# A change to a kernel

A Trainium2 kernel in raw Bass. Each change is traced through the code before it is run; then its result is given, and at the end why.

## The inputs

From the reference program:

~~~python
D_MODEL = 1024
BATCH = 1
SEQ = 512
DEPTH = 1
HEAD_DIM = D_MODEL // 16
N_FOX_HEADS = 4
N_DIL_HEADS = 4
N_CONV_GROUPS = 4
N_POOL_GROUPS = 4
D_FOX = N_FOX_HEADS * HEAD_DIM
D_DIL = N_DIL_HEADS * HEAD_DIM
D_CONV = N_CONV_GROUPS * HEAD_DIM
D_POOL = N_POOL_GROUPS * HEAD_DIM
D_MIX = D_FOX + D_DIL + D_CONV + D_POOL
POOL_GROUP = D_POOL // N_POOL_GROUPS
IN_SIZES = (D_FOX, D_FOX, D_FOX, D_DIL, D_DIL, D_DIL, D_CONV, D_CONV, D_CONV, D_POOL, N_FOX_HEADS)
D_IN = sum(IN_SIZES)
Q_BLOCK = 128
DILATION_PATTERNS = ((128, 1), (512, 4), (2048, 16))
CONV_WIDTH = 3
POOL_WINDOWS = (2, 4, 8, 16)
N_EXPERTS = 16
N_EXPERT_GROUPS = 4
EXPERTS_PER_GROUP = N_EXPERTS // N_EXPERT_GROUPS
TOP_K = 2
D_EXPERT = D_MODEL // 2
ALPHA = (2 * DEPTH) ** 0.25
BETA = (8 * DEPTH) ** -0.25
LN_EPS = 1e-5
kernel_name = 'hybrid_fox_dilated_conv_pool_grouped_moe'
_drawn_inputs = setup_inputs
def setup_inputs(seed: int = 0) -> dict:
    key = jax.random.key(seed)
    ks = jax.random.split(key, 17)
    f32 = jnp.float32
    nrm = lambda k, shape: jax.random.normal(k, shape, f32)
    return {
        'x': nrm(ks[0], (BATCH, SEQ, D_MODEL)),
        'w_in': nrm(ks[1], (DEPTH, D_MODEL, D_IN)) * D_MODEL ** -0.5,
        'b_f': 2.0 + 0.1 * nrm(ks[2], (DEPTH, N_FOX_HEADS)),
        'conv_w': nrm(ks[3], (DEPTH, CONV_WIDTH, D_CONV)) * CONV_WIDTH ** -0.5,
        'pool_w': nrm(ks[4], (DEPTH, N_POOL_GROUPS, POOL_GROUP, POOL_GROUP)) * POOL_GROUP ** -0.5,
        'pool_scale': 1.0 + 0.02 * nrm(ks[5], (DEPTH, D_POOL)),
        'w_o': nrm(ks[6], (DEPTH, D_MIX, D_MODEL)) * (D_MIX ** -0.5 * BETA),
        'ln1_g': 1.0 + 0.02 * nrm(ks[7], (DEPTH, D_MODEL)),
        'ln1_b': 0.02 * nrm(ks[8], (DEPTH, D_MODEL)),
        'w_router': nrm(ks[9], (D_MODEL, N_EXPERTS)) * D_MODEL ** -0.5,
        'router_bias': 0.01 * nrm(ks[10], (N_EXPERTS,)),
        'w_gate': nrm(ks[11], (DEPTH, N_EXPERTS, D_MODEL, D_EXPERT)) * D_MODEL ** -0.5,
        'w_up': nrm(ks[12], (DEPTH, N_EXPERTS, D_MODEL, D_EXPERT)) * D_MODEL ** -0.5,
        'w_down': nrm(ks[13], (DEPTH, N_EXPERTS, D_EXPERT, D_MODEL)) * (D_EXPERT ** -0.5 * BETA),
        'ln2_g': 1.0 + 0.02 * nrm(ks[14], (DEPTH, D_MODEL)),
        'ln2_b': 0.02 * nrm(ks[15], (DEPTH, D_MODEL)),
    }
def setup_inputs(seed=0):
    import zlib
    import numpy as np
    out = dict(_drawn_inputs(seed))
    spreads = {}
    factors = {'b_f': 26.32, 'pool_scale': 4.196, 'ln2_g': 8.275, 'ln2_b': 8.237}
    for name, (base, spread) in spreads.items():
        noise = np.random.default_rng([zlib.crc32(name.encode()), seed]).standard_normal(out[name].shape)
        drawn = base * np.exp(spread * noise) if base else spread * noise
        out[name] = __import__('jax').numpy.asarray(drawn.astype(out[name].dtype))
    for name, factor in factors.items():
        out[name] = (out[name] * factor).astype(out[name].dtype)
    return out
~~~

## The kernel

This version passes the check below. Parts that the changes do not touch are left out, as marked.

~~~python
from contextlib import ExitStack
import numpy as np
import concourse.bass as bass
from concourse import mybir
F32 = mybir.dt.float32
F32R = mybir.dt.float32r
BF16 = mybir.dt.bfloat16
I32 = mybir.dt.int32
U32 = mybir.dt.uint32
ALU = mybir.AluOpType
ACT = mybir.ActivationFunctionType
AX = mybir.AxisListType
P = 128
S = 512
D = 1024
NT = S // P
NC = D // P
HD = D // 16
GW = 4 * HD
NH = 8
E = 16
EG = 4
F = D // 2
NF = F // P
CAP = 96
# ... lines 26 to 32 left out
EPS = 1e-5
NEG = -1e30
OFF = [P * (i * (i + 1) // 2) for i in range(NT)]
PROBS = P * (NT * (NT + 1) // 2)
# ... lines 37 to 42 left out
UNITS = UNITS0 + [u for f in FILL for u in f] + [("pool", 0), ("pool", 1)]
# ... lines 44 to 49 left out
def unit_count(n):
    return sum(unit_engine(m) == unit_engine(n) for m in range(n + 1))
def unit_no(u):
    return NX + UNITS.index(u)
PIECES = [u for u in UNITS if u[0] != "pool"]
NPIECE = 4
MIX_ORDER = [0, 1, 2, 4, 5, 6, 7, 3]
def last_unit_of(k):
    name = PIECES[k][0]
    return unit_no((name, 1)) if name in ("fv", "dv") else unit_no(PIECES[k])
def piece_of(ap, k):
    name, half = PIECES[k]
# ... lines 62 to 67 left out
C_LOW = C_POOL + 34
C_ROW = C_LOW + 16
C_TOK = C_ROW + 2 * E
NCONST = C_TOK + 1 + NT
# ... lines 72 to 82 left out
        for half in range(2):
# ... lines 84 to 93 left out
    return c, selectors, np.broadcast_to(np.arange(EROWS, dtype=np.float32), (P, EROWS)).copy()
def build(nc, x, w_in, b_f, conv_w, pool_w, pool_scale, w_o, ln1_g, ln1_b, w_router, router_bias,
          w_gate, w_up, w_down, ln2_g, ln2_b, consts, selectors, slot_numbers, out):
    x1_rows = nc.dram_tensor("x1_rows", [S, D], F32, kind="Internal").ap()
# ... lines 98 to 106 left out
    x1_rows_v = x1_rows.rearrange("(t p) d -> t p d", p=P)
    with ExitStack() as ctx:
        start = {}
        def sb(name, shape, dt=F32):
            region = ctx.enter_context(nc.sbuf_tensor(name, shape, dt))
            start[name] = nc.sbuf_base - 4 * int(np.prod(shape[1:]))
            return region
        def rounded(name, region, first, n):
            return nc.alloc_sbuf_tensor_at(name, [P, n], F32R, offset=start[region] + 4 * first)
        def sem(name):
            return ctx.enter_context(nc.semaphore(name))
        WREG = NC * F
# ... lines 119 to 121 left out
        heads_region = sb("heads_region", [P, NH * S])
        v_region = sb("v_region", [P, 2 * NT * GW])
        probs_region = sb("probs_region", [P, 4 * PROBS])
# ... lines 125 to 128 left out
        cst = sb("cst", [P, NCONST])
        small = sb("small", [P, 1492])
        gate_w = [wbuf[:, 3 * b * WREG:(3 * b + 1) * WREG].rearrange("p (c n) -> p c n", c=NC) for b in range(2)]
# ... lines 132 to 138 left out
        o_w = wbuf[:, 3 * WREG:5 * WREG].rearrange("p (c n) -> p c n", c=NC)
# ... lines 140 to 159 left out
        mix_H = rounded("mix_H", "heads_region", 0, NC * S)[:, :].rearrange("p (c s) -> p c s", c=NC)
        mix_L = rounded("mix_L", "mix_region", 0, NC * S)[:, :].rearrange("p (c s) -> p c s", c=NC)
        o_L = low_w[:, 3 * WREG:5 * WREG].rearrange("p (c n) -> p c n", c=NC)
        o_H0 = rounded("o_H0", "wbuf", 5 * WREG, WREG)
        o_H1 = [rounded(f"o_H1_{c}", *place, 512) for c, place in enumerate(
            [("local_region", 512 * c) for c in range(4)]
# ... lines 166 to 171 stand in the diff
        y_sb = mix_region[:, 0:D]
        slots = cbc_region[:, 0:CAP]
        onehot = [cbc_region[:, CAP + b * 2 * CAP:CAP + (b + 1) * 2 * CAP].bitcast(BF16)
                  .rearrange("p (t s) -> p t s", t=NT) for b in range(2)]
        act_g = local_region[:, 2 * NC * CAP:2 * NC * CAP + F]
# ... lines 177 to 184 stand in the diff
        first_gate_L = [down_H[k].rearrange("p (c n) -> p c n", c=2) for k in range(4)]
        xL = [rounded(f"xL{b}", *place, NC * CAP)[:, :].rearrange("p (c s) -> p c s", c=NC)
              for b, place in enumerate([("osb_region", 0), ("cst", C_TRI)])]
        hL = rounded("hL", "cst", C_TRI + NC * CAP, NF * CAP)
        gate_L = [low_w[:, 3 * b * WREG:(3 * b + 1) * WREG].rearrange("p (c n) -> p c n", c=NC) for b in range(2)]
        up_L = [low_w[:, (3 * b + 1) * WREG:(3 * b + 2) * WREG].rearrange("p (c n) -> p c n", c=NC)
# ... lines 191 to 229 left out
        devsq = piece(NT)
        lnv = piece(NT)
        r0 = piece(NT)
        nwt = piece(4)
        rstd = piece(NT)
        nmr = piece(NT)
        sg = piece(64)
        sel = piece(64)
        rank = piece(64)
        inpair = piece(64)
        chosen = piece(64)
        first = piece(64)
        tmp64 = piece(64)
        posm = piece(64)
        gscore = piece(16)
        grank = piece(16)
        gates = piece(2 * NT)
        gsum = piece(NT)
        yrow_f = piece(2 * NT)
        yrow = piece(2 * NT).bitcast(U32)
# ... lines 250 to 259 left out
        bank = [ctx.enter_context(nc.psum_tensor(f"bank{b}", [P, 512], F32)) for b in range(8)]
# ... lines 261 to 267 left out
        g_bank, u_bank, xg_bank, y_bank, idx_bank, h_bank = bank[0], bank[1], bank[2:4], bank[4:6], bank[6], bank[7]
# ... lines 269 to 271 left out
        poolw_in, ln1_in, ln2_in, slots_in, wo_in = (sem("poolw_in"), sem("ln1_in"), sem("ln2_in"), sem("slots_in"),
                                                     sem("wo_in"))
        block_in = [sem(f"block_in_{b}") for b in BLOCKS]
        gate_in = [sem(f"gate_in{b}") for b in range(2)]
# ... lines 276 to 279 left out
        unit_full, unit_act, unit_dve = sem("unit_full"), sem("unit_act"), sem("unit_dve")
# ... lines 281 to 288 left out
        wo_full, wo_free = sem("wo_full"), sem("wo_free")
        mean_ready, rsq_ready, x1p_ready = sem("mean_ready"), sem("rsq_ready"), sem("x1p_ready")
        x1_out = [sem(f"x1_out{t}") for t in range(NT)]
        mix_high, mix_low, o_high, o_low = sem("mix_high"), sem("mix_low"), sem("o_high"), sem("o_low")
        x1t_full, x1t_act = sem("x1t_full"), sem("x1t_act")
        logit_full, esig_ready, chosen_ready, count_full = (sem("logit_full"), sem("esig_ready"),
                                                            sem("chosen_ready"), sem("count_full"))
        tok_ready, yrow_ready, most_ready, ax_ready, ax_last = (sem("tok_ready"), sem("yrow_ready"), sem("most_ready"),
                                                                sem("ax_ready"), sem("ax_last"))
        onehot_ready, idx_full, idx_ready = sem("onehot_ready"), sem("idx_full"), sem("idx_ready")
        rows_in = [sem(f"rows_in{b}") for b in range(2)]
        xg_full, xh_ready, xl_ready = sem("xg_full"), sem("xh_ready"), sem("xl_ready")
        gate_high, gate_low, up_high, up_low, up_low_last, down_high, down_low = (
            sem("gate_high"), sem("gate_low"), sem("up_high"), sem("up_low"), sem("up_low_last"), sem("down_high"),
# ... lines 303 to 308 stand in the diff
                                                "u_full", "h", "y_full", "y", "out", "gate_in", "up_in", "down_in",
                                                "dve", "slots")}
# ... lines 311 to 318 left out
        gathers_begun = sem("gathers_begun")
        def unit_emptied(eng, n):
            eng.wait_ge(unit_act if unit_engine(n) == "act" else unit_dve, unit_count(n))
# ... lines 322 to 327 left out
        def more_chunks(eng, body, after=None):
# ... lines 329 to 339 left out
        def _(sp):
# ... lines 341 to 373 left out
            sp.dma_start(o_w, w_o_v).then_inc(wo_in, 16)
            sp.wait_ge(pool_ready, 2)
            sp.dma_start(ln_gb[:, 0, :], ln1_g.broadcast_to([P, D])).then_inc(ln1_in, 16)
            sp.dma_start(ln_gb[:, 1, :], ln1_b.broadcast_to([P, D])).then_inc(ln1_in, 16)
# ... lines 378 to 380 left out
            sp.dma_start(gate_w[0].rearrange("p c n -> p (c n)"), w_gate_v[0]).then_inc(gate_in[0], 16)
            sp.dma_start(up_w[0].rearrange("p c n -> p (c n)"), w_up_v[0]).then_inc(up_in[0], 16)
            sp.dma_start(down_w[0], w_down_v[0]).then_inc(down_in[0], 16)
            sp.wait_ge(wo_full, 1)
            sp.dma_start(slots, slot_numbers[:, 0:CAP]).then_inc(slots_in, 16)
            sp.wait_ge(wo_full, NT)
# ... lines 387 to 395 stand in the diff
                sp.wait_ge(x1_out[t], 16)
# ... lines 397 to 407 stand in the diff
            sp.dma_start(ln_gb[:, 1, :], ln2_b.broadcast_to([P, D])).then_inc(ln2_in, 16)
# ... lines 409 to 415 stand in the diff
                    sp.wait_ge(g_full, e + 2)
                    sp.dma_start(gate_w[1 - b].rearrange("p c n -> p (c n)"),
                                 w_gate_v[bass.ds(e + 3, 1)].rearrange("e p n -> p (e n)"))\
                        .then_inc(gate_in[1 - b], 16)
# ... lines 420 to 426 left out
            def more(e, j, n):
                sp.dma_start(slots, slot_numbers[:, bass.ds(j * CAP, CAP)]).then_inc(m_step["slots"], 16)
                sp.dma_start(gate_w[0].rearrange("p c n -> p (c n)"),
                             w_gate_v[bass.ds(e, 1)].rearrange("e p n -> p (e n)")).then_inc(m_step["gate_in"], 16)
# ... lines 431 to 437 left out
            sp.wait_ge(y_out, 16 * (E + 1))
            more_chunks(sp, more, lambda: sp.wait_ge(m_step["out"], 16 * E * (CHUNKS - 1)))
# ... lines 440 to 451 left out
        def _(pe):
# ... lines 453 to 476 left out
            def project(u):
# ... lines 478 to 481 left out
                if name in ("fv", "dv"):
# ... lines 483 to 486 left out
                    for j in range(2):
                        t = 2 * half + j
                        tile = o[:, j * GW:(j + 1) * GW]
                        for c in range(NC):
                            high = in_H(k + c // 4)[:, c % 4, :]
# ... lines 492 to 575 left out
            def turn_pair(m):
                pe.wait_ge(head_dve, 2 * m + 2)
                if m:
                    pe.wait_ge(pair_act, m)
                else:
                    pe.wait_ge(cum_act, 6)
                for t in range(NT):
                    mm = nc.tensor.transpose(misc_bank[:, t * P:(t + 1) * P], osb[m % 2][:, t, :], ident)
                mm.then_inc(pair_full, 1)
            for h in range(NH):
# ... lines 586 to 593 left out
                if h and h % 2 == 0:
                    turn_pair(h // 2 - 1)
            pe.wait_ge(poolw_in, 64)
            for c in range(2):
                pe.wait_ge(pool_ready, c + 1)
                o = start_unit(unit_no(("pool", c)))
# ... lines 600 to 618 stand in the diff
                        nc.tensor.matmul(bank[t][:, :], part[:, c, t * P:(t + 1) * P], o_H[half][c],
                                         start=(k == 0 and part is mix_H), stop=False)
                pe.wait_ge(o_low, 4 * half + 4)
                for k, c in enumerate(MIX_ORDER):
                    mm = nc.tensor.matmul(bank[t][:, :], mix_H[:, c, t * P:(t + 1) * P],
                                          o_L[:, c, half * 512:(half + 1) * 512], start=False, stop=(k == NC - 1))
                mm.then_inc(wo_full, 1)
            def turn_x1(t):
                for half in range(2):
# ... lines 628 to 632 left out
                    mm.then_inc(x1t_full, 1)
# ... lines 634 to 682 left out
            def times_high(o, b, w, high_ready, e):
                for c in range(NC):
                    if c % 2 == 0:
                        pe.wait_ge(high_ready, e * 4 + c // 2 + 1)
                    nc.tensor.matmul(o[0:CAP, :], xH[b][:, c, :], w[:, c, :], start=(c == 0), stop=False)
                    nc.tensor.matmul(o[0:CAP, :], xL[b][:, c, :], w[:, c, :], start=False, stop=False)
            def times_low(o, b, w, c, stop=False):
                return nc.tensor.matmul(o[0:CAP, :], xH[b][:, c, :], w, start=False, stop=stop)
# ... lines 691 to 707 left out
            pe.wait_ge(rows_in[0], 16)
# ... lines 709 to 712 left out
            for c in range(NC):
                pe.wait_ge(gate_low, c // 2 + 1)
                mm = times_low(g_bank, 0, first_gate_L[c // 2][:, c % 2, :], c, c == NC - 1)
            mm.then_inc(g_full, 1)
            find_rows(2, 0)
            def expert(e, i, b, ahead):
# ... lines 719 to 731 stand in the diff
                if ahead >= 1:
                    pe.wait_ge(xh_ready, e + 2)
                    pe.wait_ge(xl_ready, e + 2)
                    times_high(g_bank, 1 - b, gate_H, gate_high, e + 1)
                pe.wait_ge(h_ready, e + 1)
                turn_h().then_inc(turned_h, 1)
                if ahead >= 1:
                    for c in range(NC):
                        if c % 2 == 0:
                            pe.wait_ge(gate_low, e * 4 + c // 2 + 5)
# ... lines 742 to 776 left out
        def _(dve):
            steps = [0]
            def done(ins):
                steps[0] += 1
                ins.then_inc(dve_step, 1)
                dve.wait_ge(dve_step, steps[0])
# ... lines 783 to 849 left out
            def empty_turned(h):
                for i in range(3):
                    dve.wait_ge(turn_full, NT * h + i + 1)
                    if h >= 2:
                        dve.wait_ge(head_full, h - 1)
                    nc.vector.tensor_copy(probsT[h % 2][:, OFF[i]:OFF[i + 1]],
                                          turn_bank[i % 2][:, 0:(i + 1) * P]).then_inc(turn_dve, 1)
            def convolve(u):
# ... lines 858 to 860 left out
                if name == "ch":
# ... lines 862 to 867 left out
                    dve.wait_ge(unit_dve, unit_count(n))
# ... lines 869 to 889 left out
            def split_mix(c):
                dve.wait_ge(mix_high, MIX_ORDER.index(c) + 1)
                nc.vector.tensor_tensor(mix_L[:, c, :], mixT[:, c, :], mix_H[:, c, :].bitcast(F32),
                                        ALU.subtract).then_inc(mix_low, 1)
            def split_out(half, k):
                cols = slice(half * 512, (half + 1) * 512)
                dve.wait_ge(o_high, 4 * half + k + 1)
                for c in (2 * k, 2 * k + 1):
# ... lines 898 to 922 stand in the diff
                cols = slice(half * 512, (half + 1) * 512)
                dve.wait_ge(wo_full, NT * half + t + 1)
                dve.wait_ge(x_in[t], 32)
                nc.vector.scalar_tensor_tensor(out=x_sb[:, t, cols], in0=x_sb[:, t, cols], scalar=ALPHA,
                                               in1=bank[t][:, :], op0=ALU.mult, op1=ALU.add,
                                               accum_out=rowsum[:, 2 * t + half:2 * t + half + 1])\
                    .then_inc(wo_free, 1)
            def first_norm(t):
                dve.wait_ge(wo_free, NT + t + 1)
                nc.vector.tensor_scalar(nmean[:, t:t + 1], rowsum[:, 2 * t:2 * t + 1], rowsum[:, 2 * t + 1:2 * t + 2],
                                        -1.0 / D, ALU.add, ALU.mult).then_inc(mean_ready, 1)
# ... lines 934 to 941 left out
                for half in range(2):
                    c = slice(4 * half, 4 * half + 4)
                    nc.vector.scalar_tensor_tensor(out=x1p(t, half), in0=contraction_order(tmp)[:, c, :],
                                                   scalar=rstd[:, t:t + 1],
                                                   in1=contraction_order(ln_gb[:, 1, :])[:, c, :],
                                                   op0=ALU.mult, op1=ALU.add).then_inc(x1p_ready, 1)
# ... lines 948 to 968 left out
            def by_group(ap):
                return ap.rearrange("p (g e) -> p g e", e=4)
# ... lines 971 to 981 left out
            best = grank.unsqueeze(2).broadcast_to([P, 16, 4])
# ... lines 983 to 992 left out
            def number_rows(e, b):
                dve.wait_ge(idx_full, e + 1)
                nc.vector.tensor_copy(idx[b][0:CAP, :], idx_bank[0:CAP, 0:1]).then_inc(idx_ready, 1)
            def split_gates(e, b):
                for k in range(4):
                    c = slice(2 * k, 2 * k + 2)
                    dve.wait_ge(gate_high, e * 4 + k + 1)
                    nc.vector.tensor_tensor(gate_L[b][:, c, :], gate_w[b][:, c, :], gate_H[:, c, :].bitcast(F32),
                                            ALU.subtract).then_inc(gate_low, 1)
            def split_ups(e, b):
                for k in range(3):
                    c = slice(2 * k, 2 * k + 2)
                    dve.wait_ge(up_high, e * 4 + k + 1)
                    nc.vector.tensor_tensor(up_L[b][:, c, :], up_w[b][:, c, :], up_H[:, c, :].bitcast(F32),
                                            ALU.subtract).then_inc(up_low, 1)
            def split_rows(e, b):
                dve.wait_ge(xh_ready, e + 1)
                for k in range(2):
                    c = slice(4 * k, 4 * k + 4)
                    ins = nc.vector.tensor_tensor(xL[b][:, c, :], xg_bank[k][:, 0:4 * CAP]
                                                  .rearrange("p (c s) -> p c s", c=4),
                                                  xH[b][:, c, :].bitcast(F32), ALU.subtract)
# ... lines 1015 to 1017 left out
                mark_slots(b, onehot[b]).then_inc(onehot_ready, 1)
            for b in range(2):
# ... lines 1020 to 1034 stand in the diff
                nc.vector.tensor_scalar(g, g, 1.0, None, ALU.add).then_inc(step, 1)
                dve.wait_ge(step, n + 1)
                nc.vector.reciprocal(g, g).then_inc(step, 1)
                dve.wait_ge(step, n + 2)
                return nc.vector.tensor_tensor(g, src, g, ALU.mult)
# ... lines 1040 to 1044 left out
            def expert(e, i, b, ahead):
# ... lines 1046 to 1051 left out
                dve.wait_ge(u_full, e + 1)
                dve.wait_ge(silu_ready, e + 1)
                nc.vector.tensor_tensor(gates_silu, u_bank[0:CAP, :], gates_silu, ALU.mult).then_inc(h_ready, 1)
# ... lines 1055 to 1057 left out
                nc.vector.tensor_tensor(hL[:, :], h_bank[:, 0:NF * CAP], hH[:, :].bitcast(F32), ALU.subtract)\
                    .then_inc(hl_ready, 1)
                if ahead >= 1:
                    split_ups(e + 1, 1 - b)
# ... lines 1062 to 1090 stand in the diff
                dve.wait_ge(m_step["idx_full"], n)
                nc.vector.tensor_copy(idx[0][0:CAP, :], idx_bank[0:CAP, 0:1]).then_inc(m_step["idx"], 1)
                dve.wait_ge(m_step["xg_full"], n)
# ... lines 1094 to 1099 left out
                dve.wait_ge(m_step["u_full"], n)
                dve.wait_ge(m_step["dve"], n * 3)
                nc.vector.tensor_tensor(more_hT, u_bank[:, 0:NF * CAP], more_g, ALU.mult).then_inc(m_step["h"], 1)
# ... lines 1103 to 1106 left out
            dve.wait_ge(y_out, 16 * (E + 1))
            more_chunks(dve, more)
            def add_rows(t):
# ... lines 1110 to 1116 left out
                nc.vector.tensor_scalar(nmean[:, t:t + 1], rowsum[:, t:t + 1], -1.0 / D, None,
                                        ALU.mult).then_inc(fin_mean, 1)
# ... lines 1119 to 1149 left out
        def _(act):
            nc.scalar.preload_act_table_set("natural_log_exp_and_others")
            steps = [0]
            def done(ins):
                steps[0] += 1
                ins.then_inc(act_step, 1)
                act.wait_ge(act_step, steps[0])
# ... lines 1157 to 1172 left out
            def empty_unit(u):
                name, half = u
                n = unit_no(u)
                src = unit_bank[n % 2][:, :]
                act.wait_ge(unit_full, n + 1)
                if name in ("fq", "dq"):
                    ins = nc.scalar.mul(qkT[:, 4 * "fd".index(name[0]) + half, :], src, HD ** -0.5)
                elif name in ("fk", "dk"):
                    ins = nc.scalar.copy(qkT[:, 4 * "fd".index(name[0]) + 2 + half, :], src)
                elif name == "cc":
                    if half:
                        unit_emptied(act, unit_no(("cb", 0)))
                    ins = nc.scalar.copy(conv_c, src)
                elif name == "pu":
                    act.wait_ge(pads_ready, 1)
                    ins = nc.scalar.copy(pool_u[half][:, 16:528], src)
                else:
                    act.wait_ge(chan_in, 16 * 8)
                    ins = nc.scalar.mul(mixT[:, 6 + half, :], src, pool_s[:, half:half + 1])
                ins.then_inc(unit_act, 1)
# ... lines 1193 to 1217 left out
            def split_mix(c):
                if c in (4, 5):
                    unit_emptied(act, unit_no(("cb", c - 4)))
                act.wait_ge(pair_act, 3)
                nc.scalar.copy(mix_H[:, c, :], mixT[:, c, :]).then_inc(mix_high, 1)
            def split_out(half, k):
                for c in (2 * k, 2 * k + 1):
                    ins = nc.scalar.copy(o_H[half][c], o_w[:, c, half * 512:(half + 1) * 512])
                ins.then_inc(o_high, 1)
            for h in range(NH):
# ... lines 1228 to 1236 left out
                for k in range(2 * NPIECE + 2 * h, min(2 * NPIECE + 2 * h + 2, len(PIECES))):
                    split_high(k)
                for u in FILL[h]:
# ... lines 1240 to 1247 stand in the diff
                nc.scalar.copy(probsT[h % 2][:, OFF[3]:OFF[3] + NT * P], turn_bank[1][:, :]).then_inc(turn_act, 1)
                if h and h % 2 == 0:
# ... lines 1250 to 1263 stand in the diff
                split_out(1, k)
            def rsqrt(t, src, junk, signal):
                done(nc.scalar.activation(junk, src, ACT.Square, bias=nmean[:, t:t + 1],
                                          accum_out=devsq[:, t:t + 1]))
                done(nc.scalar.activation(lnv[:, t:t + 1], devsq[:, t:t + 1], ACT.Ln, bias=eps, scale=1.0 / D))
                nc.scalar.activation(r0[:, t:t + 1], lnv[:, t:t + 1], ACT.Exp, scale=-0.5).then_inc(signal, 1)
            def empty_x1(t):
                for half in range(2):
# ... lines 1272 to 1282 stand in the diff
                                    x1p(NT - 1, half), ALPHA)
# ... lines 1284 to 1294 stand in the diff
                    ins = nc.scalar.copy(xH[b][:, 4 * k:4 * k + 4, :], xg_bank[k][:, 0:4 * CAP]
                                         .rearrange("p (c s) -> p c s", c=4))
                ins.then_inc(xh_ready, 1)
# ... lines 1298 to 1304 stand in the diff
            def expert(e, i, b, ahead):
                if ahead >= 1:
                    split_rows(e + 1, 1 - b)
                    split_quarters(e + 1, gate_in[1 - b], i * 16 + 16 * (b + 1), gate_w[1 - b], gate_H, gate_high)
                act.wait_ge(down_in[b], i * 16 + 16)
                for c in range(NF):
                    nc.scalar.copy(down_H[c], down_w[b][:, c, :]).then_inc(down_high, 1)
                act.wait_ge(turned_h, e + 1)
                nc.scalar.copy(hH[:, :], h_bank[:, 0:NF * CAP]).then_inc(hh_ready, 1)
# ... lines 1314 to 1334 left out
        def _(pool):
            steps = [0]
            def done(ins):
                steps[0] += 1
                ins.then_inc(pool_step, 1)
                pool.wait_ge(pool_step, steps[0])
# ... lines 1341 to 1362 left out
            low, high = slice(0, 64), slice(64, P)
            for c in range(2):
                pool.wait_ge(unit_act, unit_count(unit_no(("pu", c))))
# ... lines 1366 to 1382 left out
            def wait_apart(signal, value):
                pool.wait_ge(signal, value)
                pool.sem_inc(gathers_begun, 1)
# ... lines 1386 to 1388 left out
            for t in range(NT - 1):
                pool.wait_ge(x1p_ready, 2 * t + 2)
                for half in range(2):
# ... lines 1392 to 1397 stand in the diff
                pool.wait_ge(idx_ready, b + 1)
                gather(xg[b][0:CAP, :], x1_rows, idx[b][0:CAP, :], rows_in[b])
            pool.wait_ge(idx_ready, 3)
            pool.wait_ge(xg_full, 1)
            gather(xg[0][0:CAP, :], x1_rows, idx[0][0:CAP, :], rows_in[0])
            def split_last_ups(e, b):
                c = slice(NC - 2, NC)
                pool.wait_ge(up_high, e * 4 + 4)
                nc.gpsimd.tensor_tensor(up_L[b][:, c, :], up_w[b][:, c, :], up_H[:, c, :].bitcast(F32),
                                        ALU.subtract).then_inc(up_low_last, 1)
            split_last_ups(0, 0)
            def expert(e, i, b, ahead):
                for c in range(NF):
                    if c == 2 and ahead >= 3:
                        wait_apart(idx_ready, e + 4)
# ... lines 1413 to 1415 left out
                    nc.gpsimd.tensor_tensor(down_L[b][:, c, :], down_w[b][:, c, :], down_H[c].bitcast(F32),
                                            ALU.subtract).then_inc(down_low, 1)
# ... lines 1418 to 1424 left out
            pool.wait_ge(y_out, 16 * (E + 1))
            peak_rows = more_chunks(pool, more)
            pool.wait_ge(yrow_ready, 1)
# ... lines 1428 to 1455 left out
~~~

## The check

Each version is built for the chip and then run in the instruction-level simulator with its race detector on. The run must end, and the outputs must be finite and agree with the reference within bounds. A version can fail by a data race, a semaphore race, a deadlock, NaN or inf, wrong values, a read of memory that it has not written, or a refusal by the build. The simulator fills memory that was never written with NaN and refuses most reads of bytes that still belong to an earlier tile. The race detector takes semaphore waits and drains, with what follows from them, as order. Queue order serves between TensorE's matmuls and transposes, except in the row-tile case below; on another engine it does not order a compute instruction's write after an earlier compute instruction's read, whatever the distance. It also counts as data races, when nothing orders them, two engines on one PSUM bank and 32-partition quadrant, reads included; two matmuls from different row tiles of one tiling mode into one bank and quadrant; and two Pool instructions in which different Q7 cores both read or both write the same 16 partitions, the cores being counted from each operand's start partition. A wait on an engine's compute instruction covers its earlier compute instructions. Most reads of SBUF or PSUM bytes last written under another tensor's name are refused, padding included.

## Change 1, to the kernel above

~~~diff
--- before.py
+++ after.py
@@ -166,6 +166,8 @@
             + [("cst", C_TRI), ("cst", C_TRI + 512), ("cbc_region", 512), ("probs_region", WREG)])]
         o_H = [[o_H0[:, 512 * c:512 * (c + 1)] for c in range(NC)], [w[:, :] for w in o_H1]]
         def x1p(t, half):
+            if t == NT - 1:
+                return v_region[:, 512 * half:512 * (half + 1)].rearrange("p (c q) -> p c q", c=4)
             return o_w[:, 2 * t + half, 0:512].rearrange("p (c q) -> p c q", c=4)
         x1T = probs_region[:, 0:NC * S].rearrange("p (c s) -> p c s", c=NC)
         xg = [v_region[:, b * D:(b + 1) * D] for b in range(2)]
@@ -177,8 +179,8 @@
         xH = [rounded(f"xH{b}", "local_region", b * NC * CAP, NC * CAP)[:, :].rearrange("p (c s) -> p c s", c=NC)
               for b in range(2)]
         hH = rounded("hH", "cbc_region", 5 * CAP, NF * CAP)
-        gate_H = rounded("gate_H", "probs_region", 0, WREG)[:, :].rearrange("p (c n) -> p c n", c=NC)
-        up_H = rounded("up_H", "heads_region", 0, WREG)[:, :].rearrange("p (c n) -> p c n", c=NC)
+        gate_H = rounded("gate_H", "heads_region", 0, WREG)[:, :].rearrange("p (c n) -> p c n", c=NC)
+        up_H = rounded("up_H", "probs_region", 0, WREG)[:, :].rearrange("p (c n) -> p c n", c=NC)
         down_H012 = rounded("down_H012", "mix_region", D, 3 * D)
         down_H3 = rounded("down_H3", "probs_region", WREG, D)
         down_H = [down_H012[:, c * D:(c + 1) * D] for c in range(3)] + [down_H3[:, :]]
@@ -303,6 +305,7 @@
             sem("down_low"))
         g_full, eg_ready, silu_ready, u_full, h_ready = (sem("g_full"), sem("eg_ready"), sem("silu_ready"),
                                                          sem("u_full"), sem("h_ready"))
+        u_low_used = sem("u_low_used")
         turned_h, hh_ready, hl_ready = sem("turned_h"), sem("hh_ready"), sem("hl_ready")
         y_full, y_ready, y_out = sem("y_full"), sem("y_ready"), sem("y_out")
         m_step = {n: sem(f"more_{n}") for n in ("onehot", "idx_full", "idx", "rows", "xg_full", "xg", "g_full", "eg",
@@ -387,9 +390,10 @@
             sp.dma_start(down_w[1], w_down_v[1]).then_inc(down_in[1], 16)
             def keep_x1(t):
                 sp.wait_ge(x1p_ready, 2 * t + 2)
-                sp.dma_start(x1_rows_v[t].rearrange("p (a n) -> p a n", a=2), o_w[:, 2 * t:2 * t + 2, 0:512])\
-                    .then_inc(x1_out[t], 16)
-            for t in range(NT):
+                src = (v_region[:, 0:D].rearrange("p (a n) -> p a n", a=2) if t == NT - 1
+                       else o_w[:, 2 * t:2 * t + 2, 0:512])
+                sp.dma_start(x1_rows_v[t].rearrange("p (a n) -> p a n", a=2), src).then_inc(x1_out[t], 16)
+            for t in range(NT - 1):
                 keep_x1(t)
             sp.wait_ge(wo_full, 2 * NT)
             for t in range(2):
@@ -397,11 +401,12 @@
             sp.wait_ge(ax_ready, 2)
             sp.wait_ge(x1t_full, 4)
             sp.dma_start(gate_w[1].rearrange("p c n -> p (c n)"), w_gate_v[1]).then_inc(gate_in[1], 16)
-            for t in range(2, NT):
-                sp.wait_ge(x1_out[t], 16)
-            sp.wait_ge(ax_ready, NT - 1)
-            sp.wait_ge(ax_last, 1)
+            keep_x1(NT - 1)
+            sp.wait_ge(x1_out[2], 16)
+            sp.wait_ge(ax_ready, 3)
+            sp.wait_ge(x1t_full, 6)
             sp.dma_start(up_w[1].rearrange("p c n -> p (c n)"), w_up_v[1]).then_inc(up_in[1], 16)
+            sp.wait_ge(rows_in[0], 16)
             sp.wait_ge(gate_low, 4)
             sp.dma_start(gate_w[0].rearrange("p c n -> p (c n)"), w_gate_v[2]).then_inc(gate_in[0], 16)
             sp.dma_start(ln_gb[:, 0, :], ln2_g.broadcast_to([P, D])).then_inc(ln2_in, 16)
@@ -409,7 +414,7 @@
             sp.sem_inc(y_out, 16)
             def expert(e, i, b, ahead):
                 if ahead >= 2:
-                    sp.wait_ge(u_full, e + 1)
+                    sp.wait_ge(u_low_used, e + 1)
                     sp.dma_start(up_w[b].rearrange("p c n -> p (c n)"),
                                  w_up_v[bass.ds(e + 2, 1)].rearrange("e p n -> p (e n)")).then_inc(up_in[b], 16)
                 if ahead >= 3:
@@ -600,19 +605,20 @@
                 nc.tensor.matmul(o[:, :], pool_wd[:, c, :], pool_u[c][:, 16:528], start=True,
                                  stop=True).then_inc(unit_full, 1)
             weigh_values(NH - 1)
-            turn_pair(3)
             def project_out(t, half):
                 if half == 0 and t == 0:
                     unit_emptied(pe, unit_no(("pool", 0)))
                     unit_emptied(pe, unit_no(("pool", 1)))
                     unit_emptied(pe, unit_no(("cb", 1)))
                     pe.wait_ge(peak_ready, NT * NH)
-                    pe.wait_ge(o_high, 4)
                 if half == 1:
                     pe.wait_ge(wo_free, t + 1)
                     pe.wait_ge(o_high, 8)
                 for k, c in enumerate(MIX_ORDER):
                     if half == 0 and t == 0:
+                        if k == 4:
+                            turn_pair(3)
+                        pe.wait_ge(o_high, c // 2 + 1)
                         pe.wait_ge(mix_high, k + 1)
                         pe.wait_ge(mix_low, k + 1)
                     for part in (mix_H, mix_L):
@@ -719,13 +725,20 @@
                 if ahead >= 1:
                     pe.wait_ge(rows_in[1 - b], i * 16 + 16 * (b + 1))
                     turn_rows(xg[1 - b]).then_inc(xg_full, 1)
-                times_high(u_bank, b, up_H, up_high, e)
                 for c in range(NC):
                     if c == NC - 2:
                         pe.wait_ge(up_low_last, e + 1)
                     elif c % 2 == 0:
                         pe.wait_ge(up_low, e * 3 + c // 2 + 1)
-                    mm = times_low(u_bank, b, up_L[b][:, c, :], c, c == NC - 1)
+                    mm = nc.tensor.matmul(u_bank[0:CAP, :], xH[b][:, c, :], up_L[b][:, c, :], start=(c == 0),
+                                          stop=False)
+                mm.then_inc(u_low_used, 1)
+                for c in range(NC):
+                    if c % 2 == 0:
+                        pe.wait_ge(up_high, e * 4 + c // 2 + 1)
+                    nc.tensor.matmul(u_bank[0:CAP, :], xH[b][:, c, :], up_H[:, c, :], start=False, stop=False)
+                    mm = nc.tensor.matmul(u_bank[0:CAP, :], xL[b][:, c, :], up_H[:, c, :], start=False,
+                                          stop=(c == NC - 1))
                 mm.then_inc(u_full, 1)
                 if ahead >= 3:
                     find_rows(e + 3, 1 - b)
@@ -898,25 +911,24 @@
                     ins = nc.vector.tensor_tensor(o_L[:, c, cols], o_w[:, c, cols], o_H[half][c].bitcast(F32),
                                                   ALU.subtract)
                 ins.then_inc(o_low, 1)
-            for c in MIX_ORDER[:5]:
+            empty_turned(NH - 1)
+            for c in MIX_ORDER[:3]:
                 split_mix(c)
-            empty_turned(NH - 1)
-            for k in range(3):
-                split_out(0, k)
             empty_head(NH - 1)
-            for c in MIX_ORDER[5:7]:
+            for c in MIX_ORDER[3:7]:
                 split_mix(c)
             dve.wait_ge(mix_high, NC)
             nc.vector.tensor_tensor(mix_L[:, 3, :], misc_bank[:, :], mix_H[:, 3, :].bitcast(F32),
                                     ALU.subtract).then_inc(mix_low, 1)
-            split_out(0, 3)
+            for k in range(4):
+                split_out(0, k)
             def rsqrt_refined(t):
                 r = r0[:, t:t + 1]
-                done(nc.vector.tensor_scalar(nwt[:, 0:1], devsq[:, t:t + 1], 1.0 / D, EPS, ALU.mult, ALU.add))
-                done(nc.vector.scalar_tensor_tensor(out=nwt[:, 1:2], in0=r, scalar=r, in1=nwt[:, 0:1],
+                done(nc.vector.tensor_scalar(nwt[:, 0:1], devsq[:, t:t + 1], -0.5 / D, -0.5 * EPS, ALU.mult, ALU.add))
+                done(nc.vector.scalar_tensor_tensor(out=nwt[:, 1:2], in0=nwt[:, 0:1], scalar=r, in1=r,
                                                     op0=ALU.mult, op1=ALU.mult))
-                done(nc.vector.tensor_scalar(nwt[:, 2:3], nwt[:, 1:2], -0.5, 1.5, ALU.mult, ALU.add))
-                done(nc.vector.tensor_tensor(rstd[:, t:t + 1], nwt[:, 2:3], r, ALU.mult))
+                done(nc.vector.scalar_tensor_tensor(out=rstd[:, t:t + 1], in0=nwt[:, 1:2], scalar=1.5, in1=r,
+                                                    op0=ALU.add, op1=ALU.mult))
             def contraction_order(ap):
                 return ap.rearrange("p (q c) -> p c q", c=NC)
             def add_x(t, half):
@@ -1020,15 +1032,33 @@
                 number_rows(b, b)
             done(nc.vector.tensor_reduce(most_f[0:1, :], count_bank[0:1, 64:80], AX.X, ALU.max))
             nc.vector.tensor_copy(most[0:1, :], most_f[0:1, :]).then_inc(most_ready, 1)
-            for k in range(4):
-                dve.wait_ge(gate_high, k + 1)
-                c = slice(2 * k, 2 * k + 2)
-                nc.vector.tensor_tensor(first_gate_L[k], gate_w[0][:, c, :], gate_H[:, c, :].bitcast(F32),
-                                        ALU.subtract).then_inc(gate_low, 1)
             split_rows(0, 0)
             mark_slots(2, onehot[0]).then_inc(onehot_ready, 1)
             split_ups(0, 0)
             number_rows(2, 0)
+            done(nc.vector.tensor_scalar(tmp64, rank, 0.5, None, ALU.is_lt))
+            done(nc.vector.tensor_tensor(by_group(first), by_group(tmp64), best, ALU.mult))
+            by_tile = lambda ap: ap.rearrange("p (t e) -> p t e", e=E)
+            done(nc.vector.tensor_tensor(tmp64, sg, chosen, ALU.mult))
+            done(nc.vector.tensor_reduce(gsum, by_tile(tmp64), AX.X, ALU.add))
+            done(nc.vector.reciprocal(gsum, gsum))
+            done(nc.vector.tensor_scalar(inpair, posm, CAP - 0.5, None, ALU.is_gt))
+            done(nc.vector.tensor_tensor(by_tile(inpair), by_tile(inpair),
+                                         cst[:, C_ROW + E:C_ROW + 2 * E].unsqueeze(1).broadcast_to([P, NT, E]),
+                                         ALU.mult))
+            done(nc.vector.tensor_tensor(inpair, inpair, posm, ALU.add))
+            done(nc.vector.tensor_tensor(by_tile(inpair), by_tile(inpair),
+                                         cst[:, C_ROW:C_ROW + E].unsqueeze(1).broadcast_to([P, NT, E]), ALU.add))
+            for k in range(2):
+                if k == 1:
+                    done(nc.vector.tensor_tensor(first, chosen, first, ALU.subtract))
+                done(nc.vector.tensor_tensor(tmp64, sg, first, ALU.mult))
+                done(nc.vector.tensor_reduce(gates[:, NT * k:NT * k + NT], by_tile(tmp64), AX.X, ALU.add))
+                done(nc.vector.tensor_tensor(gates[:, NT * k:NT * k + NT], gates[:, NT * k:NT * k + NT], gsum,
+                                             ALU.mult))
+                done(nc.vector.tensor_tensor(tmp64, inpair, first, ALU.mult))
+                done(nc.vector.tensor_reduce(yrow_f[:, NT * k:NT * k + NT], by_tile(tmp64), AX.X, ALU.add))
+            nc.vector.tensor_copy(yrow, yrow_f).then_inc(yrow_ready, 1)
             base = steps[0]
             PER = 2
             def silu_up(step, n, g, src):
@@ -1062,29 +1092,6 @@
                     silu(e + 1)
             experts(dve, expert)
             steps[0] = base + PER * E
-            done(nc.vector.tensor_scalar(tmp64, rank, 0.5, None, ALU.is_lt))
-            done(nc.vector.tensor_tensor(by_group(first), by_group(tmp64), best, ALU.mult))
-            by_tile = lambda ap: ap.rearrange("p (t e) -> p t e", e=E)
-            done(nc.vector.tensor_tensor(tmp64, sg, chosen, ALU.mult))
-            done(nc.vector.tensor_reduce(gsum, by_tile(tmp64), AX.X, ALU.add))
-            done(nc.vector.reciprocal(gsum, gsum))
-            done(nc.vector.tensor_scalar(inpair, posm, CAP - 0.5, None, ALU.is_gt))
-            done(nc.vector.tensor_tensor(by_tile(inpair), by_tile(inpair),
-                                         cst[:, C_ROW + E:C_ROW + 2 * E].unsqueeze(1).broadcast_to([P, NT, E]),
-                                         ALU.mult))
-            done(nc.vector.tensor_tensor(inpair, inpair, posm, ALU.add))
-            done(nc.vector.tensor_tensor(by_tile(inpair), by_tile(inpair),
-                                         cst[:, C_ROW:C_ROW + E].unsqueeze(1).broadcast_to([P, NT, E]), ALU.add))
-            for k in range(2):
-                if k == 1:
-                    done(nc.vector.tensor_tensor(first, chosen, first, ALU.subtract))
-                done(nc.vector.tensor_tensor(tmp64, sg, first, ALU.mult))
-                done(nc.vector.tensor_reduce(gates[:, NT * k:NT * k + NT], by_tile(tmp64), AX.X, ALU.add))
-                done(nc.vector.tensor_tensor(gates[:, NT * k:NT * k + NT], gates[:, NT * k:NT * k + NT], gsum,
-                                             ALU.mult))
-                done(nc.vector.tensor_tensor(tmp64, inpair, first, ALU.mult))
-                done(nc.vector.tensor_reduce(yrow_f[:, NT * k:NT * k + NT], by_tile(tmp64), AX.X, ALU.add))
-            nc.vector.tensor_copy(yrow, yrow_f).then_inc(yrow_ready, 1)
             def more(e, j, n):
                 dve.wait_ge(m_step["slots"], n * 16)
                 mark_slots(e, onehot[0]).then_inc(m_step["onehot"], 1)
@@ -1240,8 +1247,11 @@
                     if unit_engine(unit_no(u)) == "act":
                         empty_unit(u)
                 if h == NH - 1:
-                    for c in MIX_ORDER[:5]:
-                        split_mix(c)
+                    split_mix(0)
+                    split_mix(1)
+                    act.wait_ge(wo_in, 16)
+                    act.wait_ge(unit_full, last_unit_of(len(PIECES) - 1) + 1)
+                    split_out(0, 0)
                 act.wait_ge(turn_full, NT * (h + 1))
                 if h >= 2:
                     act.wait_ge(head_full, h - 1)
@@ -1250,14 +1260,16 @@
                     m = h // 2 - 1
                     act.wait_ge(pair_full, m + 1)
                     nc.scalar.copy(mixT[:, m, :], misc_bank[:, :]).then_inc(pair_act, 1)
-            act.wait_ge(wo_in, 16)
-            act.wait_ge(unit_full, last_unit_of(len(PIECES) - 1) + 1)
-            for k in range(NT):
-                split_out(0, k)
-            for half in range(2):
-                empty_unit(("pool", half))
-                act.wait_ge(unit_act, unit_count(unit_no(("pool", half))))
-                split_mix(6 + half)
+            empty_unit(("pool", 0))
+            empty_unit(("pool", 1))
+            split_out(0, 1)
+            for k, c in enumerate((2, 4, 5, 6, 7)):
+                if c == 5:
+                    split_out(0, 2)
+                if c == 6:
+                    act.wait_ge(unit_act, unit_count(unit_no(("pool", 1))))
+                    split_out(0, 3)
+                split_mix(c)
             act.wait_ge(pair_full, 4)
             nc.scalar.copy(mix_H[:, 3, :], misc_bank[:, :]).then_inc(mix_high, 1)
             for k in range(NT):
@@ -1272,11 +1284,19 @@
                     act.wait_ge(x1t_full, 2 * t + half + 1)
                     nc.scalar.copy(x1T[:, 4 * half:4 * half + 4, t * P:(t + 1) * P],
                                    turn_bank[half][:, :].rearrange("p (c q) -> p c q", c=4)).then_inc(x1t_act, 1)
+            def split_quarters(e, loaded, count, w, high, high_ready, quarters=range(4)):
+                act.wait_ge(loaded, count)
+                for k in quarters:
+                    c = slice(2 * k, 2 * k + 2)
+                    nc.scalar.copy(high[:, c, :], w[:, c, :]).then_inc(high_ready, 1)
             for t in range(NT):
                 act.wait_ge(mean_ready, t + 1)
                 rsqrt(t, x_sb[:, t, :], squares, rsq_ready)
                 if t:
                     empty_x1(t - 1)
+                if t == NT - 1:
+                    act.wait_ge(wo_full, 2 * NT)
+                    split_quarters(0, gate_in[0], 16, gate_w[0], gate_H, gate_high, range(0, 2))
             empty_x1(NT - 1)
             for half in range(2):
                 ins = nc.scalar.mul(x_sb[:, NT - 1, :].rearrange("p (q c) -> p c q", c=NC)[:, 4 * half:4 * half + 4, :],
@@ -1284,11 +1304,7 @@
             ins.then_inc(ax_last, 1)
             act.wait_ge(logit_full, NT)
             nc.scalar.activation(sg, logit_bank[:, 0:64], ACT.Exp, scale=-1.0).then_inc(esig_ready, 1)
-            def split_quarters(e, loaded, count, w, high, high_ready):
-                act.wait_ge(loaded, count)
-                for k in range(4):
-                    c = slice(2 * k, 2 * k + 2)
-                    nc.scalar.copy(high[:, c, :], w[:, c, :]).then_inc(high_ready, 1)
+            split_quarters(0, gate_in[0], 16, gate_w[0], gate_H, gate_high, range(2, 4))
             def split_rows(e, b):
                 act.wait_ge(xg_full, e + 1)
                 for k in range(2):
@@ -1298,7 +1314,6 @@
             def exp_gates(e):
                 act.wait_ge(g_full, e + 1)
                 nc.scalar.activation(act_g[0:CAP, :], g_bank[0:CAP, :], ACT.Exp, scale=-1.0).then_inc(eg_ready, 1)
-            split_quarters(0, gate_in[0], 16, gate_w[0], gate_H, gate_high)
             split_rows(0, 0)
             split_quarters(0, up_in[0], 16, up_w[0], up_H, up_high)
             exp_gates(0)
@@ -1392,6 +1407,12 @@
                     ins = nc.gpsimd.tensor_scalar(x_sb[:, t, :].rearrange("p (q c) -> p c q", c=NC)
                                                   [:, 4 * half:4 * half + 4, :], x1p(t, half), ALPHA, None, ALU.mult)
                 ins.then_inc(ax_ready, 1)
+            pool.wait_ge(wo_full, 2 * NT)
+            for k in range(4):
+                pool.wait_ge(gate_high, k + 1)
+                c = slice(2 * k, 2 * k + 2)
+                nc.gpsimd.tensor_tensor(first_gate_L[k], gate_w[0][:, c, :], gate_H[:, c, :].bitcast(F32),
+                                        ALU.subtract).then_inc(gate_low, 1)
             for t in range(NT):
                 pool.wait_ge(x1_out[t], 16)
             for b in range(2):
~~~

### Trace

1. The hunks, in order.
   - `x1p(NT-1)` moves from `o_w` to `v_region[0:1024]`.
   - `gate_H` goes to `heads_region`, `up_H` to `probs_region`.
   - New semaphore `u_low_used`.
   - SP: `keep_x1(3)` comes later with a `v_region` source. The `up_w[1]` load waits for `x1_out[2]`, `ax_ready` 3 and `x1t_full` 6. A `rows_in[0]` wait is added.
   - SP expert: the `up_w[b]` reload waits for `u_low_used`.
   - PE: `turn_pair(3)` sits inside `project_out(0,0)` at k=4, with a per-chunk `o_high` wait. The up product takes its low part first.
   - DVE: reordered mix and out splits, a three-step `rsqrt_refined`, `first_gate_L` removed, routing tail moved before `base`.
   - ACT: `split_out` and pool units reordered, and the first two `gate_H` quarters come early.
   - Pool: makes `first_gate_L`.

2. Does the head-7 hand-off lock up? ACT at h=7 gives `mix_high` 1 and 2 and `o_high` 1, then waits for `turn_full` 32 and does `turn_act`. DVE now starts with `empty_turned(7)`, which needs only PE's transposes and `head_full` 6. PE's `weigh_values(7)` follows the pool units. ACT's new early wait on the last piece's `unit_full` needs PE to pass its fills. `weigh_values(7)`, the consumer of head 7's turned probabilities, stands after PE's head loop and the pool units, so nothing printed makes those fills depend on this `turn_act`. The body of PE's head loop is left out.

3. Chunk counts. ACT's order is 0, 1, 2, 4, 5, 6, 7, then 3, equal to `MIX_ORDER`. DVE runs `[:3]`, `empty_head(7)`, `[3:7]` = 4, 5, 6, 7, then 3. PE waits for `o_high` 1,1,2,3,3,4,4,2. At k=3 it needs `o_high` 3, which ACT gives before `split_mix(5)` and before its `pair_full` 4 wait. `mix_low` 4 comes after `empty_head(7)`, which needs only `weigh_values(7)`. At k=4 `turn_pair(3)` needs `head_dve` 8, given by the same `empty_head(7)`. ACT's `mix_H[3]` needs `pair_full` 4, issued at k=4, while PE waits for `mix_high` 8 only at k=7. No cycle appears.

4. Can `misc_bank` be `bank[0]`, so that the transpose breaks an open group? In the passing order k=0 wrote `bank[0]` with `start` before DVE read `misc_bank` for `mix_low` 8, so the two differ. Can `bank[0]` be the bank that `empty_head(7)` still reads? The old `head_dve` 8 wait before k=0 is gone. The printed waits before the first matmul cover unit banks (`unit_emptied`) and scores (`peak_ready`), which fits banks 0 to 3 being those four. The assignment lines are left out.

5. Pool units on ACT. Both are emptied, then `act.wait_ge(unit_act, unit_count(unit_no(("pool", 1))))` stands before `split_mix(6)`, covering both `mixT[6]` and `mixT[7]`.

6. `rsqrt_refined`: nwt0 = -0.5(v+eps), nwt1 = nwt0·r·r, rstd = (nwt1+1.5)·r. This is the same Newton step, each link closed by `done`.

7. `x1p(3)` in `v_region`. DVE writes after `wo_full` 8, past all value reads by PE. Readers are PE, ACT's `ax_last` multiply and SP's DMA. The next writer is the gather to `xg[0]`, which waits for `x1_out[3]` and `idx_ready` 1. ACT's multiply precedes `esig_ready`, DVE uses that before idx, and a wait covers earlier ACT work. PE's turn precedes its logits likewise. Both views carry the name `v_region`. The places of `tmp` and `squares` are left out.

8. `up_w[1]` lies over `o_w` chunks 4 to 7. After the move only `x1p(2)` lives there. Its readers are SP (`x1_out[2]`), Pool (`ax_ready` 3) and PE (`x1t_full` 6), and all are waited. Dropping `ax_last` is matched by the move to `v_region`.

9. `gate_H` over `mix_H`. ACT waits for `wo_full` 8, so PE is finished, and DVE's reads lie behind `mix_low`. Could `tmp` or `squares` be in `heads_region` or in the first 4096 columns of `mix_region`? The first norm's waits, `wo_free` 5, allow it to run while PE still reads `mix_H` and `mix_L` for later tiles, so the passing code would already race there. `up_H` over `x1T` is written after ACT's `logit_full` 4.

10. Pool's `first_gate_L`. It writes `mix_region` D..4D and `probs_region` WREG.. after `wo_full` 8, which ends the `mix_L` and `o_H1` reads. All operands are SBUF, the same kind as in `split_last_ups`. `gate_high` 3 and 4 come after ACT's `logit_full`, which needs only earlier Pool work. Do DVE's routing temporaries share `mix_region`, where DVE order used to protect them? Those lines are left out; the named pieces (`tmp64`, `inpair`, `posm`) lie in `small`.

11. `gate_low` now has two incrementers. DVE's fifth needs `gate_high` 5, hence ACT's `exp_gates(0)`, hence `g_full` 1, hence PE having seen `gate_low` 4 from Pool. No wait can be met by the wrong one. SP's `rows_in[0]` ≥ 16 is met by the first gather only, because the next waits for `xg_full` 1. SP's load of `w_gate_v[2]` is not needed by that gather.

12. The up product. e=0: `up_low` 1, 2, 3 for c=0, 2, 4, `up_low_last` 1 for c=6, then `up_high` 1 to 4. e=7: `up_low` 22 to 24, `up_high` 29 to 32. e=15: `up_low` 46 to 48, last 16. `start` is on c=0 low and covers the same 96×512 outputs as the rest; `stop` is on the last xL product. `xL[b]` was awaited before the gate product of the same expert.

13. The earlier `up_w[b]` reload. PE's low matmuls follow every `up_low` and `up_low_last`, and those follow `up_high`, so DVE, Pool and ACT reads of `up_w[b]` are complete at `u_low_used`. The high pass reads only `up_H`. Its next overwrite by ACT is in left-out lines; the old last u matmul and the new one both signal `u_full` and precede `turned_h`.

14. The routing tail. It writes `tmp64`, `first`, `gsum`, `inpair`, `gates`, `yrow_f` and `yrow`, not `posm`, `chosen` or `sg`. The `idx_full` 3 wait precedes it, so PE's and `mark_slots`' earlier uses are over. Had `mark_slots` read a changed piece, the old `more` would have read it changed too. `base = steps[0]` is taken afterwards, so the expert counts shift together. `cst` from `C_ROW` was read after the experts before, so the earlier read finds the same constants.

15. Forecast: no printed line yields a fault. The riskiest access is Pool's early write of `first_gate_L` into `mix_region`, closed against PE by `pool.wait_ge(wo_full, 2 * NT)`. Next is `bank[0]` before `head_dve` 8. If either failed it would be as a data race. A pass is expected.

Verdict before the run: it passes the check (chance of passing: 77 in 100).

### Result

The version passed the check.

## Why change 1 passed

A near version deadlocked:

~~~text
DeadlockException: Deadlock detected!
simulate(): machine quiescent with 41 timeline(s) still parked — deadlock:
  core 0 I-153: parked on SemWait { wait: SyncWait { sync_type: semaphore, id: 252, ant_name: Some("gathers_begun"), wait_mode: sem_ge_imm, wait_value: Some(2), wait_reg: None }, receive_overhead_ns: 0 }
  core 0 I-1802: parked on SemWait { wait: SyncWait { sync_type: semaphore, id: 186, ant_name: Some("rows_in0"), wait_mode: sem_ge_imm, wait_value: Some(16), wait_reg: None }, receive_overhead_ns: 29 }
[cut]
~~~

From that version to this one (the hunks that bear on the fault; 2 others are left out):

~~~diff
--- before.py
+++ after.py
@@ -407,5 +407,5 @@
             sp.wait_ge(x1t_full, 6)
             sp.dma_start(up_w[1].rearrange("p c n -> p (c n)"), w_up_v[1]).then_inc(up_in[1], 16)
-            sp.wait_ge(gathers_begun, 2)
+            sp.wait_ge(rows_in[0], 16)
             sp.wait_ge(gate_low, 4)
             sp.dma_start(gate_w[0].rearrange("p c n -> p (c n)"), w_gate_v[2]).then_inc(gate_in[0], 16)
@@ -1297,5 +1297,5 @@
                 if t == NT - 1:
                     act.wait_ge(wo_full, 2 * NT)
-                    split_quarters(0, gate_in[0], 16, gate_w[0], gate_H, gate_high, range(0, 1))
+                    split_quarters(0, gate_in[0], 16, gate_w[0], gate_H, gate_high, range(0, 2))
             empty_x1(NT - 1)
             for half in range(2):
@@ -1305,4 +1305,5 @@
             act.wait_ge(logit_full, NT)
             nc.scalar.activation(sg, logit_bank[:, 0:64], ACT.Exp, scale=-1.0).then_inc(esig_ready, 1)
+            split_quarters(0, gate_in[0], 16, gate_w[0], gate_H, gate_high, range(2, 4))
             def split_rows(e, b):
                 act.wait_ge(xg_full, e + 1)
@@ -1416,5 +1417,5 @@
                 pool.wait_ge(x1_out[t], 16)
             for b in range(2):
-                wait_apart(idx_ready, b + 1)
+                pool.wait_ge(idx_ready, b + 1)
                 gather(xg[b][0:CAP, :], x1_rows, idx[b][0:CAP, :], rows_in[b])
             pool.wait_ge(idx_ready, 3)
~~~

The riskiest hand-off is the first expert's gate split. Pool now makes `first_gate_L` before the gathers and waits for `pool.wait_ge(gate_high, k + 1)` with k = 0 to 3, so ACT must raise `gate_high` to 4 without needing any gather.

It does. `split_quarters(..., range(0, 2))` follows `wo_full` 8 and gives 1 and 2. `split_quarters(..., range(2, 4))` follows the `esig_ready` activation and gives 3 and 4. Both stand before `split_rows(0, 0)`, whose `xg_full` 1 needs PE to have passed `rows_in[0]`.

The near version had only `range(0, 1)` there, and the second call was missing, so `gate_high` stopped at 1. Pool would wait for 2 and reach none of its gathers. I-1802, likely PE, is parked on `rows_in0` at 16. I-153, likely SP, is parked on `gathers_begun` at 2, which the near version's `wait_apart` calls after the split would have raised. ACT would stay at `xg_full` 1, with no later copy of the gate quarters within reach.

Counting these signals comes from the code. The message confirms the two parked waits but, as cut, shows no Pool wait. Restoring only the quarters while keeping `gathers_begun` is not run.

On a chip. No chip run of this version is shown, and a pass in the simulator leaves that open.

The trace in hindsight. The forecast was right. Step 10 decided it: quarters 3 and 4 come from ACT after `logit_full`, before any gather is needed. Step 11 adds that SP's later gate load is not needed by the gather.

Step 13 is false where it says "The high pass reads only `up_H`": its matmuls also read `xH[b]` and `xL[b]`. The reload of `up_w[b]` stays safe.

Recounted and correct: the `o_high` waits 1,1,2,3,3,4,4,2, and for e=15 `up_low` 46 to 48.

Steps 2, 4, 7, 9, 10 and 13 leaned on left-out lines: PE's head loop, the bank map, the places of `tmp`, `squares` and DVE's routing temporaries, and the next `up_H` overwrite. The pass shows no race detected there in the simulator.

To carry over. When a split into quarters is divided over several calls and its consumer moves to another engine ahead of the gathers, add up the quarter ranges and check that the full count is raised before the producer first waits on anything behind those gathers.
